# Sample-side value products of the forgetting attention and the memory attention: probabilities become the stationary operand, with row staging buffers and a transpose back

A Trainium2 kernel in raw Bass, reviewed for correctness before it was run.

## The reference

~~~python
import jax, jax.numpy as jnp
from jax import lax
import numpy as np
D_MODEL = 1024
BATCH = 1
SEQ = 256
DEPTH = 1
DEC_BATCH = 8
DEC_SEQ = 16
PAST_LEN = 512
CHUNK = 64
Q_BLOCK = 128
N_MEM = 256
EPS = 1e-6
NEG_INF = -1e30
FOX_HEADS = 8
FOX_HEAD_DIM = 64
FOX_WIDTH = FOX_HEADS * FOX_HEAD_DIM
FOX_SCALE = FOX_HEAD_DIM ** -0.5
FORGET_BIAS_INIT = 2.0
MLA_HEADS = 8
MLA_NOPE = 64
MLA_ROPE = 32
MLA_V = 64
MLA_Q_LORA = 256
MLA_KV_LORA = 256
MLA_SCALE = (MLA_NOPE + MLA_ROPE) ** -0.5
ROPE_BASE = 10000.0
X_HEADS = 4
X_HEAD_DIM = 128
X_WIDTH = X_HEADS * X_HEAD_DIM
X_SCALE = X_HEAD_DIM ** -0.5
N_EXPERTS = 32
TOP_K = 4
EXPERT_FF = D_MODEL
SWIGLU_LIMIT = 7.0
SWIGLU_ALPHA = 1.702
MOE_BLOCK = 128
IN_SIZES = (FOX_WIDTH, FOX_WIDTH, FOX_WIDTH, FOX_HEADS, MLA_Q_LORA, MLA_KV_LORA, MLA_ROPE, D_MODEL, D_MODEL)
IN_DIM = 3 * FOX_WIDTH + FOX_HEADS + MLA_Q_LORA + MLA_KV_LORA + MLA_ROPE + 2 * D_MODEL
kernel_name = 'hybrid_fox_mla_moe_streaming_step'
def rmsnorm(x, g):
    xf = x.astype(jnp.float32)
    y = xf * lax.rsqrt(jnp.mean(xf * xf, axis=-1, keepdims=True) + EPS)
    return (y * g.astype(jnp.float32)).astype(x.dtype)
def rope(x, pos):
    half = x.shape[-1] // 2
    inv_freq = ROPE_BASE ** (-jnp.arange(half, dtype=jnp.float32) / half)
    ang = pos.astype(jnp.float32)[:, None] * inv_freq[None, :]
    ang = ang.reshape((ang.shape[0],) + (1,) * (x.ndim - 3) + (half,))
    cos, sin = jnp.cos(ang), jnp.sin(ang)
    xf = x.astype(jnp.float32)
    x1, x2 = xf[..., :half], xf[..., half:]
    return jnp.concatenate([x1 * cos - x2 * sin, x2 * cos + x1 * sin], axis=-1).astype(x.dtype)
def split_points():
    pts, acc = [], 0
    for s in IN_SIZES[:-1]:
        acc += s
        pts.append(acc)
    return pts
def mixer_inputs(h, pos, p):
    B, T = h.shape[:2]
    z = h @ p['w_in']
    fq, fk, fv, f_logit, q_c, kv_c, k_r, g_a, g_b = jnp.split(z, split_points(), axis=-1)
    fq = fq.reshape(B, T, FOX_HEADS, FOX_HEAD_DIM)
    fk = fk.reshape(B, T, FOX_HEADS, FOX_HEAD_DIM)
    fv = fv.reshape(B, T, FOX_HEADS, FOX_HEAD_DIM)
    logf = jax.nn.log_sigmoid((f_logit + p['b_f']).astype(jnp.float32))
    q = (rmsnorm(q_c, p['g_q']) @ p['w_uq']).reshape(B, T, MLA_HEADS, MLA_NOPE + MLA_ROPE)
    q_nope = q[..., :MLA_NOPE]
    q_rope = rope(q[..., MLA_NOPE:], pos)
    q_lat = jnp.einsum('bthn,chn->bthc', q_nope, p['w_uk'])
    ckv = rmsnorm(kv_c, p['g_kv'])
    krope = rope(k_r, pos)
    return fq, fk, fv, logf, q_lat, q_rope, ckv, krope, jax.nn.sigmoid(g_a), jax.nn.sigmoid(g_b)
def fox_attend(q, k, v, cum_q, cum_k, qpos, kpos):
    s = jnp.einsum('bqhd,bkhd->bhqk', q, k).astype(jnp.float32) * FOX_SCALE
    s = s + jnp.swapaxes(cum_q, 1, 2)[..., :, None] - jnp.swapaxes(cum_k, 1, 2)[..., None, :]
    mask = kpos[None, :] <= qpos[:, None]
    pr = jax.nn.softmax(jnp.where(mask, s, NEG_INF), axis=-1)
    return jnp.einsum('bhqk,bkhd->bqhd', pr.astype(v.dtype), v)
def mla_attend(q_lat, q_rope, ckv, krope, qpos, kpos):
    s = (jnp.einsum('bqhc,bkc->bhqk', q_lat, ckv) + jnp.einsum('bqhr,bkr->bhqk', q_rope, krope)).astype(jnp.float32) * MLA_SCALE
    mask = (kpos[None, :] // CHUNK) <= (qpos[:, None] // CHUNK)
    pr = jax.nn.softmax(jnp.where(mask, s, NEG_INF), axis=-1)
    return jnp.einsum('bhqk,bkc->bqhc', pr.astype(ckv.dtype), ckv)
def sweep_query_blocks(block_fn, seq_len):
    starts = jnp.arange(seq_len // Q_BLOCK, dtype=jnp.int32) * Q_BLOCK
    out = jnp.swapaxes(lax.map(block_fn, starts), 0, 1)
    return out.reshape((out.shape[0], seq_len) + out.shape[3:])
def qslice(a, s0):
    return lax.dynamic_slice_in_dim(a, s0, Q_BLOCK, axis=1)
def mixer_output(fox_o, mla_lat, g_fox, g_mla, p):
    B, T = fox_o.shape[:2]
    a = fox_o.reshape(B, T, FOX_WIDTH) @ p['w_o_fox']
    mla_o = jnp.einsum('bthc,chv->bthv', mla_lat, p['w_uv']).reshape(B, T, MLA_HEADS * MLA_V)
    b = mla_o @ p['w_o_mla']
    return (g_fox * a + g_mla * b) @ p['w_out']
def mem_kv(mem, p):
    B, M = mem.shape[:2]
    m = rmsnorm(mem, p['g_mem'])
    k = (m @ p['w_xk']).reshape(B, M, X_HEADS, X_HEAD_DIM)
    v = (m @ p['w_xv']).reshape(B, M, X_HEADS, X_HEAD_DIM)
    return k, v
def cross_attend(h, mk, mv, p):
    B, T = h.shape[:2]
    q = (h @ p['w_xq']).reshape(B, T, X_HEADS, X_HEAD_DIM)
    s = jnp.einsum('bthd,bmhd->bhtm', q, mk).astype(jnp.float32) * X_SCALE
    pr = jax.nn.softmax(s, axis=-1)
    o = jnp.einsum('bhtm,bmhd->bthd', pr.astype(mv.dtype), mv).reshape(B, T, X_WIDTH)
    return o @ p['w_xo']
def moe(h, p):
    T, D = h.shape
    logits = (h @ p['w_router']).astype(jnp.float32) + p['b_router'].astype(jnp.float32)
    top_val, top_idx = lax.top_k(logits, TOP_K)
    gate_w = jax.nn.softmax(top_val, axis=-1)
    n_assign = T * TOP_K
    flat_e = top_idx.reshape(-1).astype(jnp.int32)
    flat_tok = jnp.repeat(jnp.arange(T, dtype=jnp.int32), TOP_K)
    flat_w = gate_w.reshape(-1)
    order = jnp.argsort(flat_e)
    sorted_e = flat_e[order]
    counts = jnp.zeros((N_EXPERTS,), jnp.int32).at[flat_e].add(1)
    padded = (counts + MOE_BLOCK - 1) // MOE_BLOCK * MOE_BLOCK
    pad_end = jnp.cumsum(padded)
    pad_start = pad_end - padded
    grp_start = jnp.cumsum(counts) - counts
    dest = pad_start[sorted_e] + jnp.arange(n_assign, dtype=jnp.int32) - grp_start[sorted_e]
    n_blocks = -(-(n_assign + N_EXPERTS * (MOE_BLOCK - 1)) // MOE_BLOCK)
    n_rows = n_blocks * MOE_BLOCK
    row_tok = jnp.zeros((n_rows,), jnp.int32).at[dest].set(flat_tok[order])
    row_w = jnp.zeros((n_rows,), jnp.float32).at[dest].set(flat_w[order])
    block_e = jnp.minimum(jnp.searchsorted(pad_end, jnp.arange(n_blocks, dtype=jnp.int32) * MOE_BLOCK, side='right'), N_EXPERTS - 1)
    xb = h[row_tok].reshape(n_blocks, MOE_BLOCK, D)
    def expert_block(args):
        xblk, e = args
        gu = xblk @ p['w_gu'][e] + p['b_gu'][e]
        gate = jnp.minimum(gu[..., :EXPERT_FF], SWIGLU_LIMIT)
        up = jnp.clip(gu[..., EXPERT_FF:], -SWIGLU_LIMIT, SWIGLU_LIMIT)
        glu = gate * jax.nn.sigmoid(gate * SWIGLU_ALPHA)
        return ((up + 1.0) * glu) @ p['w_down'][e] + p['b_down'][e]
    yb = lax.map(expert_block, (xb, block_e)).reshape(n_rows, D)
    y = jnp.zeros((T, D), jnp.float32).at[row_tok].add(yb.astype(jnp.float32) * row_w[:, None])
    return y.astype(h.dtype)
def residual_tail(x, mix, mk, mv, p):
    x = x + mix
    x = x + cross_attend(rmsnorm(x, p['g_x']), mk, mv, p)
    h = rmsnorm(x, p['g_ffn'])
    B, T, D = h.shape
    return x + moe(h.reshape(B * T, D), p).reshape(B, T, D)
def prompt_layer(x, mem, p):
    S = x.shape[1]
    pos = jnp.arange(S, dtype=jnp.int32)
    h = rmsnorm(x, p['g_mix'])
    fq, fk, fv, logf, q_lat, q_rope, ckv, krope, g_a, g_b = mixer_inputs(h, pos, p)
    cum = jnp.cumsum(logf, axis=1)
    def fox_block(s0):
        qpos = s0 + jnp.arange(Q_BLOCK, dtype=jnp.int32)
        return fox_attend(qslice(fq, s0), fk, fv, qslice(cum, s0), cum, qpos, pos)
    def mla_block(s0):
        qpos = s0 + jnp.arange(Q_BLOCK, dtype=jnp.int32)
        return mla_attend(qslice(q_lat, s0), qslice(q_rope, s0), ckv, krope, qpos, pos)
    fox_o = sweep_query_blocks(fox_block, S)
    mla_lat = sweep_query_blocks(mla_block, S)
    mix = mixer_output(fox_o, mla_lat, g_a, g_b, p)
    mk, mv = mem_kv(mem, p)
    x = residual_tail(x, mix, mk, mv, p)
    return x, fk, fv, logf, ckv, krope, mk, mv
def sample_layer(x, c_fk, c_fv, c_logf, c_ckv, c_krope, c_mk, c_mv, p):
    past, T = c_fk.shape[1], x.shape[1]
    qpos = past + jnp.arange(T, dtype=jnp.int32)
    kpos = jnp.arange(past + T, dtype=jnp.int32)
    h = rmsnorm(x, p['g_mix'])
    fq, fk, fv, logf, q_lat, q_rope, ckv, krope, g_a, g_b = mixer_inputs(h, qpos, p)
    k_all = jnp.concatenate([c_fk.astype(fk.dtype), fk], axis=1)
    v_all = jnp.concatenate([c_fv.astype(fv.dtype), fv], axis=1)
    cum = jnp.cumsum(jnp.concatenate([c_logf.astype(jnp.float32), logf], axis=1), axis=1)
    fox_o = fox_attend(fq, k_all, v_all, cum[:, past:], cum, qpos, kpos)
    ckv_all = jnp.concatenate([c_ckv.astype(ckv.dtype), ckv], axis=1)
    krope_all = jnp.concatenate([c_krope.astype(krope.dtype), krope], axis=1)
    mla_lat = mla_attend(q_lat, q_rope, ckv_all, krope_all, qpos, kpos)
    mix = mixer_output(fox_o, mla_lat, g_a, g_b, p)
    x = residual_tail(x, mix, c_mk.astype(x.dtype), c_mv.astype(x.dtype), p)
    return x, fk, fv, logf, ckv, krope
def setup_inputs(seed: int = 0) -> dict:
    key = jax.random.key(seed)
    ks = jax.random.split(key, 40)
    f32 = jnp.float32
    def nrm(i, shape, scale=1.0):
        return scale * jax.random.normal(ks[i], shape, f32)
    def gain(i, shape):
        return 1.0 + 0.05 * jax.random.normal(ks[i], shape, f32)
    L = DEPTH
    return {
        'x_prompt': nrm(0, (BATCH, SEQ, D_MODEL)),
        'x_sample': nrm(1, (DEC_BATCH, DEC_SEQ, D_MODEL)),
        'mem_prompt': nrm(2, (BATCH, N_MEM, D_MODEL)),
        'cache_fox_k': nrm(3, (L, DEC_BATCH, PAST_LEN, FOX_HEADS, FOX_HEAD_DIM)),
        'cache_fox_v': nrm(4, (L, DEC_BATCH, PAST_LEN, FOX_HEADS, FOX_HEAD_DIM)),
        'cache_fox_logf': jax.nn.log_sigmoid(FORGET_BIAS_INIT + nrm(5, (L, DEC_BATCH, PAST_LEN, FOX_HEADS))),
        'cache_mla_ckv': nrm(6, (L, DEC_BATCH, PAST_LEN, MLA_KV_LORA)),
        'cache_mla_krope': nrm(7, (L, DEC_BATCH, PAST_LEN, MLA_ROPE)),
        'cache_mem_k': nrm(8, (L, DEC_BATCH, N_MEM, X_HEADS, X_HEAD_DIM)),
        'cache_mem_v': nrm(9, (L, DEC_BATCH, N_MEM, X_HEADS, X_HEAD_DIM)),
        'g_mix': gain(10, (L, D_MODEL)),
        'w_in': nrm(11, (L, D_MODEL, IN_DIM), D_MODEL ** -0.5),
        'b_f': FORGET_BIAS_INIT + nrm(12, (L, FOX_HEADS), 0.1),
        'g_q': gain(13, (L, MLA_Q_LORA)),
        'w_uq': nrm(14, (L, MLA_Q_LORA, MLA_HEADS * (MLA_NOPE + MLA_ROPE)), MLA_Q_LORA ** -0.5),
        'g_kv': gain(15, (L, MLA_KV_LORA)),
        'w_uk': nrm(16, (L, MLA_KV_LORA, MLA_HEADS, MLA_NOPE), MLA_KV_LORA ** -0.5),
        'w_uv': nrm(17, (L, MLA_KV_LORA, MLA_HEADS, MLA_V), MLA_KV_LORA ** -0.5),
        'w_o_fox': nrm(18, (L, FOX_WIDTH, D_MODEL), FOX_WIDTH ** -0.5),
        'w_o_mla': nrm(19, (L, MLA_HEADS * MLA_V, D_MODEL), (MLA_HEADS * MLA_V) ** -0.5),
        'w_out': nrm(20, (L, D_MODEL, D_MODEL), D_MODEL ** -0.5),
        'g_x': gain(21, (L, D_MODEL)),
        'g_mem': gain(22, (L, D_MODEL)),
        'w_xq': nrm(23, (L, D_MODEL, X_WIDTH), D_MODEL ** -0.5),
        'w_xk': nrm(24, (L, D_MODEL, X_WIDTH), D_MODEL ** -0.5),
        'w_xv': nrm(25, (L, D_MODEL, X_WIDTH), D_MODEL ** -0.5),
        'w_xo': nrm(26, (L, X_WIDTH, D_MODEL), X_WIDTH ** -0.5),
        'g_ffn': gain(27, (L, D_MODEL)),
        'w_router': nrm(28, (L, D_MODEL, N_EXPERTS), D_MODEL ** -0.5),
        'b_router': nrm(29, (L, N_EXPERTS), 0.01),
        'w_gu': nrm(30, (L, N_EXPERTS, D_MODEL, 2 * EXPERT_FF), D_MODEL ** -0.5),
        'b_gu': nrm(31, (L, N_EXPERTS, 2 * EXPERT_FF), 0.01),
        'w_down': nrm(32, (L, N_EXPERTS, EXPERT_FF, D_MODEL), EXPERT_FF ** -0.5),
        'b_down': nrm(33, (L, N_EXPERTS, D_MODEL), 0.01),
        'g_final': gain(34, (D_MODEL,)),
    }
def reference(x_prompt, x_sample, mem_prompt, cache_fox_k, cache_fox_v, cache_fox_logf, cache_mla_ckv,
              cache_mla_krope, cache_mem_k, cache_mem_v, g_mix, w_in, b_f, g_q, w_uq, g_kv, w_uk, w_uv,
              w_o_fox, w_o_mla, w_out, g_x, g_mem, w_xq, w_xk, w_xv, w_xo, g_ffn, w_router, b_router,
              w_gu, b_gu, w_down, b_down, g_final):
    xp, xs = x_prompt, x_sample
    pk, pv, pl, pc, pr, pmk, pmv = [], [], [], [], [], [], []
    sk, sv, sl, sc, sr = [], [], [], [], []
    for l in range(DEPTH):
        p = {'g_mix': g_mix[l], 'w_in': w_in[l], 'b_f': b_f[l], 'g_q': g_q[l], 'w_uq': w_uq[l],
             'g_kv': g_kv[l], 'w_uk': w_uk[l], 'w_uv': w_uv[l], 'w_o_fox': w_o_fox[l],
             'w_o_mla': w_o_mla[l], 'w_out': w_out[l], 'g_x': g_x[l], 'g_mem': g_mem[l],
             'w_xq': w_xq[l], 'w_xk': w_xk[l], 'w_xv': w_xv[l], 'w_xo': w_xo[l], 'g_ffn': g_ffn[l],
             'w_router': w_router[l], 'b_router': b_router[l], 'w_gu': w_gu[l], 'b_gu': b_gu[l],
             'w_down': w_down[l], 'b_down': b_down[l]}
        xp, fk, fv, lf, ck, kr, mk, mv = prompt_layer(xp, mem_prompt, p)
        pk.append(fk); pv.append(fv); pl.append(lf); pc.append(ck); pr.append(kr); pmk.append(mk); pmv.append(mv)
        xs, fk2, fv2, lf2, ck2, kr2 = sample_layer(xs, cache_fox_k[l], cache_fox_v[l], cache_fox_logf[l],
                                                   cache_mla_ckv[l], cache_mla_krope[l], cache_mem_k[l],
                                                   cache_mem_v[l], p)
        sk.append(fk2); sv.append(fv2); sl.append(lf2); sc.append(ck2); sr.append(kr2)
    y_prompt = rmsnorm(xp, g_final)
    y_sample = rmsnorm(xs, g_final)
    p_fox_k = jnp.stack(pk); p_fox_v = jnp.stack(pv); p_fox_logf = jnp.stack(pl)
    p_mla_ckv = jnp.stack(pc); p_mla_krope = jnp.stack(pr)
    p_mem_k = jnp.stack(pmk); p_mem_v = jnp.stack(pmv)
    s_fox_k = jnp.stack(sk); s_fox_v = jnp.stack(sv); s_fox_logf = jnp.stack(sl)
    s_mla_ckv = jnp.stack(sc); s_mla_krope = jnp.stack(sr)
    return (y_prompt, y_sample, p_fox_k, p_fox_v, p_fox_logf, p_mla_ckv, p_mla_krope, p_mem_k, p_mem_v,
            s_fox_k, s_fox_v, s_fox_logf, s_mla_ckv, s_mla_krope)
_drawn_inputs = setup_inputs
def setup_inputs(seed=0):
    import zlib
    import numpy as np
    out = dict(_drawn_inputs(seed))
    spreads = {}
    factors = {'g_q': 2.774, 'b_gu': 8.0, 'b_down': 8.0}
    for name, (base, spread) in spreads.items():
        noise = np.random.default_rng([zlib.crc32(name.encode()), seed]).standard_normal(out[name].shape)
        drawn = base * np.exp(spread * noise) if base else spread * noise
        out[name] = __import__('jax').numpy.asarray(drawn.astype(out[name].dtype))
    for name, factor in factors.items():
        out[name] = (out[name] * factor).astype(out[name].dtype)
    return out
~~~

## The kernel before

This version passed the check below.

Parts that the change does not touch are left out, as marked.

~~~python
from contextlib import ExitStack
import numpy as np
import concourse.bass as bass
from concourse import mybir
F32 = mybir.dt.float32
BF16 = mybir.dt.bfloat16
I32 = mybir.dt.int32
U32 = mybir.dt.uint32
ALU = mybir.AluOpType
ACT = mybir.ActivationFunctionType
X = mybir.AxisListType.X
P = 128
D = 1024
KD = D // P
NT = 3
TOK = NT * P
NB, NQ = 8, 16
PAST = 512
KT = PAST // P
H = 8
FW = 512
LORA = 256
ROPE = 32
QH = 96
XH, XD, MEM = 4, 128, 256
NE = 32
TOPK = 4
CAP = 64
OVER = 24
NBLK = NE + OVER
EPS = 1e-6
NEG = -1e30
FOX_SCALE = 64 ** -0.5
MLA_SCALE = 96 ** -0.5
X_SCALE = 128 ** -0.5
LIMIT, ALPHA = 7.0, 1.702
SLOT = 2048
NRING = 8
C_FQ, C_FK, C_FV, C_FL, C_QC, C_KV, C_KR, C_G = 0, 512, 1024, 1536, 1544, 1800, 2056, 2088
CONST = {}
# ... lines 41 to 46 left out
NCONST = _at
def constants():
# ... lines 49 to 54 left out
    strict = (p[:, None] < p[None, :]).astype(np.float32)
    put("ident", np.eye(P, dtype=np.float32))
    put("tri", np.concatenate([strict] * 3 + [incl] * 4 + [np.ones((P, P), np.float32)], 1))
    same = p[:, None] // NQ == p[None, :] // NQ
    put("blocktri", incl * same)
    put("causal", np.where(p[None, :] <= p[:, None], 0, NEG).astype(np.float32))
    put("chunk", np.where(p[None, :] // 64 <= p[:, None] // 64, 0, NEG).astype(np.float32))
    q = p % NQ
    j = np.arange(NQ)
    new = np.full((P, 15, NQ), NEG, np.float32)
    new[:, 7] = np.where(j[None, :] <= q[:, None], 0, NEG)
    put("foxnew", new)
    new = np.full((P, 15, NQ), NEG, np.float32)
    new[:, 7] = 0
    put("mlanew", new)
# ... lines 70 to 75 left out
    put("iota", np.tile(np.arange(64, dtype=np.float32), (P, 1)))
    put("i64", np.tile(64 * np.arange(64, dtype=np.float32), (P, 1)))
# ... lines 78 to 84 left out
def build(nc, d, out):
    ctx = ExitStack()
    with ctx:
        def sb(name, shape, dt=F32):
            return ctx.enter_context(nc.sbuf_tensor(name, shape, dt))
        def sem(name):
            return ctx.enter_context(nc.semaphore(name))
        ring = sb("ring", [P, 12, SLOT])
        low = ring[:, 8:11, :].rearrange("p s n -> p (s n)")
        gates = low.rearrange("p (n t) -> p n t", n=16)
        fk = low[:, 0:1536].rearrange("p (t n) -> p t n", t=NT)
        qc = low[:, 1536:2304].rearrange("p (t n) -> p t n", t=NT)
        qcT = low[:, 2304:3072].rearrange("p (c t) -> p c t", c=2)
        qnT = low[:, 3072:4608].rearrange("p (c t) -> p c t", c=4)
        qrope = low[:, 4608:5376].rearrange("p (t h r) -> p t h r", t=NT, r=ROPE)
        skT = [low[:, 3072 * i:3072 * i + 2048].rearrange("p (g s) -> p g s", g=4) for i in range(2)]
        scT = [low[:, 3072 * i + 2048:3072 * i + 3072].rearrange("p (c s) -> p c s", c=2) for i in range(2)]
        xkT = [low[:, 1024 * i:1024 * i + 1024].rearrange("p (h s) -> p h s", h=XH) for i in range(2)]
        prob = [ring[:, 11, 512 * i:512 * i + 512] for i in range(4)]
        sprob = [ring[:, 11, 640 * i:640 * i + 640] for i in range(3)]
        probTs = sb("probTs", [P, SLOT])
        probT = [probTs[:, 512 * i:512 * i + 512] for i in range(4)]
        sprobT = [probTs[:, 640 * i:640 * i + 640].rearrange("p (k m) -> p k m", k=5) for i in range(3)]
        ukT = probTs[:, 0:1024].rearrange("p (g c) -> p g c", g=4)
        con = sb("con", [P, NCONST])
        xr = sb("xr", [P, NT, D])
        xflat = xr[:, :, :].rearrange("p t n -> p (t n)")
        qpair = xflat[:, 0:1024].rearrange("p (b g m) -> p b g m", b=NB, g=4)
        qrS = xflat[0:ROPE, 1024:2048].rearrange("p (b h q) -> p b h q", b=NB, h=H)
        cumS = xflat[64:128, 2048:2688]
        sel8 = xflat[64:128, 1024:2048].rearrange("p (b m) -> p b m", b=NB)
        logfw = xflat[:, 2944:3008]
        hT = sb("hT", [P, KD, TOK])
        fqT = sb("fqT", [P, 4, TOK])
        fkT = sb("fkT", [P, 4, TOK])
        fv = sb("fv", [P, NT, FW])
        att = sb("att", [P, 2688])
        ckv = att[:, 0:768].rearrange("p (t n) -> p t n", t=NT)
        ckvT = att[:, 768:1536].rearrange("p (c t) -> p c t", c=2)
        krT = att[:, 1536:1920]
        qrT = att[:, 1920:2688].rearrange("p (c t) -> p c t", c=2)
        xn2 = low[:, 2048:5120].rearrange("p (t n) -> p t n", t=NT)
        qlf = sb("latent", [P, 2 * H * TOK])
        ql = qlf[:, 0:4096].rearrange("p (c h t) -> p c h t", c=2, h=H)
        qs = qlf[:, 4096:6144].rearrange("p (c b h q) -> p c b h q", c=2, b=NB, h=H)
        foxT = sb("foxT", [P, 4, TOK])
        mlaT = sb("mlaT", [P, 4, TOK])
        mlaf = mlaT[:, :, :].rearrange("p g t -> p (g t)")
        junk = probTs[:, 1024:2048]
        junk2 = low[:, 5376:5632]
        srT = [mlaf[0:ROPE, 512 * i:512 * i + 512] for i in range(2)]
        lgc = foxT[:, 0, 0:256].rearrange("p (k b h) -> p k b h", k=KT, b=NB)
        small = sb("small", [P, 160])
        memx = qlf[:, 0:2048].rearrange("p (t n) -> p t n", t=2)
        memT = qlf[:, 2048:4096].rearrange("p (k t) -> p k t", k=KD)
        mk = qlf[:, 4096:5120].rearrange("p (t n) -> p t n", t=2)
        mv = qlf[:, 5120:6144].rearrange("p (t n) -> p t n", t=2)
        mkTs = foxT[:, :, :].rearrange("p g t -> p (g t)")[:, 0:1024].rearrange("p (h s) -> p h s", h=XH)
        xqT, xoT = fqT, fkT
        xpair = fv[:, :, :].rearrange("p t n -> p (t n)")[:, 0:1024].rearrange("p (b h m) -> p b h m", b=NB, h=XH)
        cols = small[:, 0:64]
        bf_b = small[:, 64:72]
        br_b = small[:, 72:104]
        logf = small[:, 104:128].rearrange("p (t h) -> p t h", t=NT)
        gq_c = small[:, 128:130]
        gx_c = small[:, 130:138]
        gf_c = small[:, 138:146]
        gm_c = small[:, 146:154]
        gmem_c = sb("gmem_c", [P, KD])
        gkv_b = sb("gkv_b", [P, LORA])
        krope = sb("krope", [P, NT, ROPE])
        cumT = xflat[0:72, 2688:2944]
        wr = sb("wr", [P, KD, NE])
# ... lines 158 to 198 left out
        bstage = att[0:NE, 1536:2560]
        bmid = low[0:NE, 5120:5632].bitcast(BF16)
        pair_row = hT[:, 0:4, :]
        pair_gate = hT[:, 4:8, :]
# ... lines 203 to 206 left out
        psum = [ctx.enter_context(nc.psum_tensor(f"bank{i}", [P, 512], F32))[:, :] for i in range(8)]
        def cc(name, rows=P):
            a, n = CONST[name]
            return con[0:rows, a:a + n]
        ident = cc("ident")
        t0 = CONST["tri"][0]
        ones = con[:, t0 + 896:t0 + 1024]
        incl_ones = con[:, t0 + 768:t0 + 1024]
        x3_dram = nc.dram_tensor("x3_normed", [TOK, D], F32).ap()
# ... lines 216 to 281 left out
        def open_bank(pe, key):
# ... lines 283 to 285 left out
            return psum[n % 8]
        def full(key):
            return bank_full[groups[key] % 8]
        def free(key):
# ... lines 290 to 342 left out
        NPRE = len(stream)
# ... lines 344 to 348 left out
        GU_SLOT = [(NPRE + c) % NRING for c in range(KD)]
        GU_LOADS = [loads[s] for s in GU_SLOT]
        DOWN_SLOT = [8, 9, 10, 11]
# ... lines 352 to 364 left out
        UNITS = prompt_units("fox") + prompt_units("mla")
        XUNITS = prompt_units("mem")
        NU, NXU = len(UNITS), len(XUNITS)
        NLOADS = 9
        SU = 2 * NB
        LAG_T, LAG_V = 2, 3
        U_SAMPLE = NU
        U_MEM = NU + SU
        U_SMEM = NU + SU + NXU
        def width(kind, t):
            return 2 * P if kind == "mem" else P * (t + 1)
        S_COL = {}
# ... lines 377 to 384 left out
        def _(pe):
# ... lines 386 to 601 left out
            def turn_cache(b):
                s = arrived(pe, ("sk", b))
                k3 = kview(s, KT, FW)
                for g in range(4):
                    ps = open_bank(pe, ("skT", b, g))
                    for k in range(KT):
                        i = pe.transpose(ps[:, P * k:P * k + P], k3[:, k, P * g:P * g + P], ident)
                    done(i, ("skT", b, g))
                used_last(pe, i, ("sk", b))
                s = arrived(pe, ("sc", b))
                c3 = kview(s, KT, LORA)
                for c in range(2):
                    ps = open_bank(pe, ("scT", b, c))
                    for k in range(KT):
                        i = pe.transpose(ps[:, P * k:P * k + P], c3[:, k, P * c:P * c + P], ident)
                    done(i, ("scT", b, c))
                ps = open_bank(pe, ("srT", b))
                for k in range(KT):
                    i = pe.transpose(ps[0:ROPE, P * k:P * k + P],
                                     ring[:, s, 1024:1152].rearrange("p (k n) -> p k n", k=KT)[:, k, :], ident)
                done(i, ("srT", b))
            def sample_scores(b):
# ... lines 624 to 648 left out
                    mm(ps[:, :], lat[c], scT[b % 2][:, c, :], c == 0, False)
                i = mm(ps[:, :], rot, srT[b % 2], False, True)
                done(i, ("sS", 2 * b + 1))
            def sample_turn(n):
                pe.wait_ge(prob_ready, U_SAMPLE + n + 1)
                ps = open_bank(pe, ("sT", n))
                for k in range(KT):
                    i = pe.transpose(ps[:, P * k:P * k + P], sprob[n % 3][:, P * k:P * k + P], ident)
                done(i, ("sT", n))
                ps = open_bank(pe, ("sTn", n))
                i = pe.transpose(ps[:, 0:P], sprob[n % 3][:, 512:640], ident)
                done(i, ("sTn", n))
            def sample_values(n):
                b = n // 2
                pt = sprobT[n % 3]
                pe.wait_ge(free(("sT", n)), count(("sT", n)))
                pe.wait_ge(free(("sTn", n)), count(("sTn", n)))
                if n % 2 == 0:
                    s = arrived(pe, ("sv", b))
                    v3 = kview(s, KT, FW)
                    ps = open_bank(pe, ("sV", n))
                    for g in range(4):
                        for k in range(5):
                            v = v3[:, k, P * g:P * g + P] if k < KT else fv[:, 2, P * g:P * g + P]
                            i = mm(ps[:, 32 * g:32 * g + 32], v, pt[:, k, 32 * g:32 * g + 32], g == 0 and k == 0, k == 4)
                    done(i, ("sV", n))
                    used_last(pe, i, ("sv", b))
                else:
                    c3 = kview(place[("sc", b)] % NRING, KT, LORA)
                    ps = open_bank(pe, ("sV", n))
                    for c in range(2):
                        for k in range(5):
                            v = c3[:, k, P * c:P * c + P] if k < KT else ckv[:, 2, P * c:P * c + P]
                            i = mm(ps[:, P * c:P * c + P], v, pt[:, k, :], c == 0 and k == 0, k == 4)
                    done(i, ("sV", n))
                    used_last(pe, i, ("sc", b))
            pe.wait_ge(free("cumS"), count("cumS"))
            pe.wait_ge(free("cumN"), count("cumN"))
            turn_cache(0)
            for b in range(NB + 1):
                if b < NB:
                    sample_scores(b)
                if b >= 1:
                    for n in (2 * b - 2, 2 * b - 1):
                        sample_turn(n)
                if b + 1 < NB:
                    turn_cache(b + 1)
                if b >= 1:
                    for n in (2 * b - 2, 2 * b - 1):
                        sample_values(n)
            s = arrived(pe, "uv")
            uv = kview(s, 2, 512)
            pe.wait_ge(free(("sV", SU - 1)), count(("sV", SU - 1)))
            for g in range(4):
                ps = open_bank(pe, ("mo", g))
                for e in range(2):
                    for c in range(2):
                        h = 2 * g + e
                        o, w = ps[64 * e:64 * e + 64, :], uv[:, c, 64 * h:64 * h + 64]
                        mm(o[:, 0:256], w, ql[:, c, h, :], c == 0, c == 1)
                        i = mm(o[:, 256:TOK].rearrange("p (b q) -> p b q", q=NQ), w, qs[:, c, :, h, :], False, c == 1)
                done(i, ("mo", g))
            used_last(pe, i, "uv")
            for j in range(8):
                s = arrived(pe, ("g", j))
                for m in range(2):
                    i = project_T(("g", 2 * j + m), s, P * m, hT)
                used_last(pe, i, ("g", j))
            for g in range(4):
                pe.wait_ge(free(("mo", g)), count(("mo", g)))
            for j in range(2):
                for w, src in (("w_o_fox", foxT), ("w_o_mla", mlaT)):
                    arrived(pe, (w, j))
                for n in range(4):
                    for w, src in (("w_o_fox", foxT), ("w_o_mla", mlaT)):
                        s = place[(w, j)] % NRING
                        key = (w, 4 * j + n)
# ... lines 726 to 749 left out
            for t in range(2):
                for j in range(2):
                    pe.wait_ge(free(("xk", t, j)), count(("xk", t, j)))
            for h in range(XH):
                ps = open_bank(pe, ("mkT", h))
                for t in range(2):
                    i = pe.transpose(ps[:, P * t:P * t + P], mk[:, t, P * h:P * h + P], ident)
                done(i, ("mkT", h))
            rms_turn("xT", lambda t: (xn_ready, NT + 2 + t + 1), NT)
# ... lines 759 to 761 left out
            for j in range(2):
# ... lines 763 to 765 left out
                used_last(pe, i, ("xq", j))
            for h in range(XH):
                pe.wait_ge(free(("xq", h)), count(("xq", h)))
                pe.wait_ge(free(("mkT", h)), count(("mkT", h)))
# ... lines 770 to 773 left out
            def mem_turn(b):
                s = arrived(pe, ("cm", b))
                k3 = kview(s, 2, FW)
                for hh in range(2):
                    ps = open_bank(pe, ("cK", b, hh))
                    for h in range(2):
                        for k in range(2):
                            i = pe.transpose(ps[:, 256 * h + P * k:256 * h + P * k + P],
                                             k3[:, k, P * (2 * hh + h):P * (2 * hh + h) + P], ident)
                    done(i, ("cK", b, hh))
            def mem_scores(b):
                for hh in range(2):
                    pe.wait_ge(free(("cK", b, hh)), count(("cK", b, hh)))
                if b == 0:
                    pe.wait_ge(pairs_ready, 2)
                ps = open_bank(pe, ("cS", b))
                for h in range(XH):
                    i = mm(ps[32 * h:32 * h + 32, 0:MEM], xpair[:, b, h, :], xkT[b % 2][:, h, :], True, True)
                done(i, ("cS", b))
            def mem_probs(b):
                pe.wait_ge(prob_ready, U_SMEM + b + 1)
                ps = open_bank(pe, ("cT", b))
                for k in range(2):
                    i = pe.transpose(ps[:, P * k:P * k + P], prob[b % 4][:, P * k:P * k + P], ident)
                done(i, ("cT", b))
            def mem_values(b):
                pe.wait_ge(free(("cT", b)), count(("cT", b)))
                s = place[("cm", b)] % NRING
                v3 = ring[:, s, 1024:2048].rearrange("p (k n) -> p k n", k=2)
                ps = open_bank(pe, ("cV", b))
                for h in range(XH):
                    for k in range(2):
                        i = mm(ps[:, NQ * h:NQ * h + NQ], v3[:, k, P * h:P * h + P],
                               probT[b % 4][:, P * k + 32 * h:P * k + 32 * h + NQ], h == 0 and k == 0, k == 1)
                done(i, ("cV", b))
                used_last(pe, i, ("cm", b))
            mem_turn(0)
            for b in range(NB + 1):
                if b < NB:
                    mem_scores(b)
                if b + 1 < NB:
                    mem_turn(b + 1)
                if b >= 1:
                    mem_probs(b - 1)
                    mem_values(b - 1)
            pe.wait_ge(free(("cV", NB - 1)), count(("cV", NB - 1)))
            for j in range(2):
                s = arrived(pe, ("xo", j))
                for t in range(NT):
                    ps = open_bank(pe, ("xo", t, j))
                    for k in range(4):
                        i = mm(ps[:, :], xoT[:, k, P * t:P * t + P], kview(s, 4, 512)[:, k, :], k == 0, k == 3)
                    done(i, ("xo", t, j))
                used_last(pe, i, ("xo", j))
            rms_turn("rT", lambda t: (xn_ready, 2 * NT + 2 + t + 1), NT)
            for t in range(NT):
                for half in range(2):
                    pe.wait_ge(free(("rT", t, half)), count(("rT", t, half)))
                ps = open_bank(pe, ("lg", t))
                for k in range(KD):
                    i = mm(ps[:, 0:NE], hT[:, k, P * t:P * t + P], wr[:, k, :], k == 0, k == KD - 1)
                done(i, ("lg", t))
            pe.wait_ge(masks_ready, 1)
            ps = open_bank(pe, "rank")
            first = True
            for t in range(NT):
                mm(ps[:, NE * t:NE * t + NE], con[:, t0:t0 + P], chosen[:, t, :], first, t == 0)
# ... lines 841 to 851 left out
            for name, columns in (("pair_row", slotf), ("pair_gate", gatew)):
                for t in range(NT):
                    ps = open_bank(pe, (name, t))
                    for k in range(TOPK):
                        i = mm(ps[:, P * k:P * k + P], bc(columns[:, TOPK * t + k:TOPK * t + k + 1], [P, P]), ident,
                               k == 0, k == TOPK - 1)
                    done(i, (name, t))
# ... lines 859 to 861 left out
            def turn_rows():
                for k in range(KD):
                    i = pe.transpose(xTp[:, CAP * k:CAP * k + CAP], xg[:, P * k:P * k + P], ident[0:CAP, 0:CAP])
                i.then_inc(xT_full, 1)
            def add_shares(b, steps):
                if 0 in steps:
                    pe.wait_ge(share_ready, b + 1)
                for i in steps:
                    t, half = i // 2, i % 2
                    if i >= 3:
                        pe.wait_ge(shares_added, b * 6 + (i - 2))
                    o = slice(CAP * half, CAP * half + CAP)
                    mm(psum[5 + i % 3][:, :], share[o, P * t:P * t + P], ysb[o, :], True, True).then_inc(shares_full, 1)
            pe.wait_ge(blocks_ready, 1)
# ... lines 876 to 879 left out
            with pe.Fori(0, nblk) as b:
                pe.wait_ge(xT_ready, b + 1)
                for half in range(2):
                    o = slice(CAP * half, CAP * half + CAP)
                    mm(gate[o, :], sel, bias3[:, 512 * half:512 * half + 512], True, False)
                    mm(up[o, :], sel, bias3[:, 1024 + 512 * half:1536 + 512 * half], True, False)
# ... lines 886 to 917 left out
        def _(sp):
# ... lines 919 to 938 left out
            sp.wait_ge(bias_moved, 96)
            sp.wait_ge(full(("cT", NB - 1)), count(("cT", NB - 1)))
            sp.wait_ge(full(("rT", 2, 1)), count(("rT", 2, 1)))
            sp.wait_ge(scratch_written, 16)
            for c in range(4):
# ... lines 944 to 965 left out
        def _(pool):
# ... lines 967 to 985 left out
            put("fox_v", fv, fv_written)
            pool.wait_ge(full(("sS", SU - 1)), count(("sS", SU - 1)))
            pool.wait_ge(full(("mo", 3)), count(("mo", 3)))
            pool.dma_start(memx, d["mem_prompt"].rearrange("b (t p) n -> p (b t) n", p=P)).then_inc(mem_loaded, 16)
            pool.dma_start(xr[:, 0:2, :], d["x_prompt"].rearrange("b (t p) n -> p (b t) n", p=P)).then_inc(x_again, 16)
# ... lines 991 to 1050 left out
        def _(dve):
# ... lines 1052 to 1057 left out
            def take(key):
                dve.wait_ge(full(key), count(key))
                return bank(key)
            def give(ins, key):
# ... lines 1062 to 1133 left out
            dve.wait_ge(logf_ready, NT)
            v.tensor_copy(logfw.rearrange("p (b h) -> p b h", b=NB), bc(logf[:, 2:3, :], [P, NB, H])).then_inc(logf_wide, 1)
            for c in range(2):
                ps = take(("qcT", c))
# ... lines 1138 to 1160 left out
            for e in range(4):
                for c in range(2):
                    last = v.tensor_copy(qrS[:, :, 4 * c + e, :],
                                         qrT[32 * e:32 * e + 32, c, 256:384].rearrange("p (b q) -> p b q", q=NQ))
            last.then_inc(pairs_ready, 1)
            def part1(u, unit):
                kind, t, hs = unit
# ... lines 1168 to 1171 left out
                if kind != "mem":
                    if u >= 4:
                        dve.wait_ge(full(("T", u - 4)), count(("T", u - 4)))
                    a = CONST["z1" if kind == "fox" else "z2"][0]
                    mask = con[:, a + P * (1 - t):a + 2 * P]
# ... lines 1177 to 1198 left out
            def sample_part1(n):
# ... lines 1200 to 1203 left out
                if n >= 3:
                    dve.wait_ge(full(("sTn", n - 3)), count(("sTn", n - 3)))
                a = CONST["mlanew" if n % 2 else "foxnew"][0] + NQ * (7 - b)
                i = v.tensor_tensor(p[:, 512:640], new[:, P * (n % 2):P * (n % 2) + P], con[:, a:a + P], ALU.add)
# ... lines 1208 to 1224 left out
            def cache_out(b):
                if b >= 2:
                    dve.wait_ge(full(("sS", 2 * b - 3)), count(("sS", 2 * b - 3)))
                for g in range(2):
                    copy_out(("skT", b, g), skT[b % 2][:, g, :])
# ... lines 1230 to 1264 left out
            dve.wait_ge(free(("xq", 3)), count(("xq", 3)))
            v.tensor_copy(xpair[:, :, :, 0:NQ], xqT[:, :, 256:384].rearrange("p h (b q) -> p b h q", q=NQ)).then_inc(pairs_ready, 1)
            pipeline(XUNITS, U_MEM)
            def mem_part1(b):
# ... lines 1269 to 1280 left out
            def mem_out(b):
                if b >= 2:
                    dve.wait_ge(full(("cS", b - 2)), count(("cS", b - 2)))
                ps = take(("cK", b, 0))
                give(v.tensor_copy(xkT[b % 2][:, 0:2, :], ps[:, :].rearrange("p (h s) -> p h s", h=2)), ("cK", b, 0))
# ... lines 1286 to 1300 left out
            for t in range(NT):
# ... lines 1302 to 1312 left out
                if t < NT - 1:
                    link(last)
            last.then_inc(masks_ready, 1)
            for t in range(NT):
                dve.wait_ge(top_exp, t + 1)
# ... lines 1318 to 1346 left out
            for n in range(n12):
                last = v.tensor_scalar(pick[:, n, :], cc("iota"), inblk[:, n:n + 1], cc("tokid")[:, n // TOPK:n // TOPK + 1], ALU.is_equal, ALU.mult)
            last.then_inc(pick_ready, 1)
            link(v.tensor_tensor(o_cmp, bc(oincl.unsqueeze(1), [P, OVER, NE]), bc(cc("iota")[:, 0:OVER].unsqueeze(2), [P, OVER, NE]), ALU.is_le))
            link(v.tensor_reduce(bexp[:, NE:NBLK], o_cmp, X, ALU.add))
# ... lines 1352 to 1414 left out
        def _(act):
# ... lines 1416 to 1434 left out
            def take(key):
                act.wait_ge(full(key), count(key))
                return bank(key)
            def give(ins, key):
                ins.then_inc(free(key), 1)
            def copy_out(key, dst, n=None, rows=P):
                ps = take(key)
                give(a.copy(dst, ps[0:rows, 0:n] if n else ps), key)
# ... lines 1443 to 1471 left out
            for h in range(H):
                ps = take(("ql", h, 1))
                a.copy(ql[:, 1, h, :], ps[:, 0:256])
                give(a.copy(qs[:, 1, :, h, :], ps[:, 256:TOK].rearrange("p (b q) -> p b q", q=NQ)), ("ql", h, 1))
            for c in range(2):
                copy_out(("qrT", c), qrT[:, c, :], TOK)
            SCALES = {"fox": FOX_SCALE, "mla": MLA_SCALE, "mem": X_SCALE}
            def exps(u, unit):
# ... lines 1480 to 1482 left out
                act.wait_ge(score_max, u + 1)
                if kind == "mem" and u - 4 >= U_MEM:
                    act.wait_ge(full(turn_key(u - 4)), count(turn_key(u - 4)))
                for n in range(2):
                    dst = prob[u % 4][:, w * n:w * n + w]
                    src = bank(("S", u))[:, w * n:w * n + w] if kind == "mem" else dst
                    last = a.activation(dst, src, ACT.Exp, bias=nm[:, n:n + 1], scale=SCALES[kind], accum_out=sm[:, n:n + 1])
                last.then_inc(exp_done, 1)
                if kind == "mem":
                    act.wait_ge(exp_done, u + 1)
                    give(a.nop(), ("S", u))
            def probs_out(u, unit):
                kind, t, hs = unit
                n = 2 * width(kind, t)
                if u - 4 >= (0 if kind != "mem" else U_MEM):
                    act.wait_ge(full(("V", u - 4)), count(("V", u - 4)))
                copy_out(("T", u), probT[u % 4][:, 0:n], n)
            def values_out(u, unit):
                kind, t, hs = unit
                ps = take(("V", u))
                c = slice(P * t, P * t + P)
                if kind == "fox":
                    e, g = 64 * (hs[0] % 2), hs[0] // 2
                    last = a.copy(foxT[e:e + 64, g:g + 2, c], ps[e:e + 64, 0:256].rearrange("p (n q) -> p n q", n=2))
                elif kind == "mla":
                    last = a.copy(ql[:, :, hs[0]::4, c], ps[:, :].rearrange("p (c n q) -> p c n q", c=2, n=2))
                else:
                    last = a.copy(xoT[:, hs[0]:hs[0] + 2, c], ps[:, 0:256].rearrange("p (n q) -> p n q", n=2))
                give(last, ("V", u))
            def pipeline(units, u0):
                n = len(units)
# ... lines 1514 to 1521 left out
            def cache_out(b):
                if b >= 2:
                    act.wait_ge(full(("sS", 2 * b - 3)), count(("sS", 2 * b - 3)))
                for g in range(2, 4):
                    copy_out(("skT", b, g), skT[b % 2][:, g, :])
                copy_out(("scT", b, 1), scT[b % 2][:, 1, :])
                copy_out(("srT", b), srT[b % 2], 512, ROPE)
            def sample_exps(n):
                u = U_SAMPLE + n
                mx, nm, sm, rc, m1 = softmax_cols(u)
                act.wait_ge(score_max, u + 1)
                p = sprob[n % 3]
                sc = MLA_SCALE if n % 2 else FOX_SCALE
                give(a.activation(p[:, 0:512], bank(("sS", n))[:, :], ACT.Exp, bias=nm[:, 0:1], scale=sc, accum_out=sm[:, 0:1]), ("sS", n))
                a.activation(p[:, 512:640], p[:, 512:640], ACT.Exp, bias=nm[:, 0:1], scale=sc, accum_out=sm[:, 1:2]).then_inc(exp_done, 1)
            def sample_probs_out(n):
                if n >= 3:
                    act.wait_ge(full(("sV", n - 3)), count(("sV", n - 3)))
                ps = take(("sT", n))
                give(a.copy(sprobT[n % 3][:, 0:4, :], ps[:, :].rearrange("p (k m) -> p k m", k=4)), ("sT", n))
                copy_out(("sTn", n), sprobT[n % 3][:, 4, :], P)
            def sample_values_out(n):
                b = n // 2
                c = slice(256 + NQ * b, 256 + NQ * b + NQ)
                ps = take(("sV", n))
                if n % 2:
                    last = a.copy(qs[:, :, b, :, :], ps[:, 0:256].rearrange("p (c h q) -> p c h q", c=2, h=H))
                else:
                    pair = ps[:, 0:P].rearrange("p (g m) -> p g m", g=4)
                    a.copy(foxT[0:64, :, c], pair[0:64, :, 0:NQ])
                    last = a.copy(foxT[64:128, :, c], pair[64:128, :, NQ:2 * NQ])
                give(last, ("sV", n))
            act.wait_ge(fk_written, 32)
            cache_out(0)
            for b in range(NB + 1):
                if b < NB:
                    sample_exps(2 * b)
                    sample_exps(2 * b + 1)
                if b >= 1:
                    for n in (2 * b - 2, 2 * b - 1):
                        sample_probs_out(n)
                if b + 1 < NB:
                    cache_out(b + 1)
                if b >= 1:
                    for n in (2 * b - 2, 2 * b - 1):
                        sample_values_out(n)
            for g in range(4):
                copy_out(("mo", g), mlaT[:, g, :], TOK)
            for n in range(16):
                ps = take(("g", n))
                give(a.activation(gates[:, n, :], ps[:, 0:TOK], ACT.Sigmoid), ("g", n))
                act.wait_ge(free(("g", n)), count(("g", n)))
                a.nop().then_inc(gates_ready, 1)
                if n == KD:
                    act.wait_ge(mem_loaded, 16)
                    for t in range(2):
                        squares(NT + t, memx[:, t, :])
            def mem_rows_out(w, m):
                for j in range(2):
                    for t in range(2):
                        copy_out((w, t, j), m[:, t, 256 * j:256 * j + 256], 256)
            mem_rows_out("xk", mk)
            for t in range(NT):
                act.wait_ge(free(("out", t, 3)), count(("out", t, 3)))
                squares(NT + 2 + t, xr[:, t, :])
            mem_rows_out("xv", mv)
            for h in range(XH):
                copy_out(("mkT", h), mkTs[:, h, :], MEM)
            for h in range(XH):
                copy_out(("xq", h), xqT[:, h, :], TOK)
            pipeline(XUNITS, U_MEM)
            def mem_out(b):
                if b >= 2:
                    act.wait_ge(full(("cS", b - 2)), count(("cS", b - 2)))
                ps = take(("cK", b, 1))
                give(a.copy(xkT[b % 2][:, 2:4, :], ps[:, :].rearrange("p (h s) -> p h s", h=2)), ("cK", b, 1))
            def mem_exps(b):
                u = U_SMEM + b
                mx, nm, sm, rc, _ = softmax_cols(u)
                act.wait_ge(score_max, u + 1)
                act.wait_ge(full(turn_key(u - 4)), count(turn_key(u - 4)))
                give(a.activation(prob[b % 4][:, 0:MEM], bank(("cS", b))[:, 0:MEM], ACT.Exp, bias=nm[:, 0:1], scale=X_SCALE,
                                  accum_out=sm[:, 0:1]), ("cS", b))
                act.wait_ge(free(("cS", b)), count(("cS", b)))
                a.nop().then_inc(exp_done, 1)
            def mem_probs_out(b):
                key = ("V", U_MEM + b) if b < 4 else ("cV", b - 4)
                act.wait_ge(full(key), count(key))
                copy_out(("cT", b), probT[b % 4][:, 0:256], 256)
            def mem_values_out(b):
                ps = take(("cV", b))
                c = slice(256 + NQ * b, 256 + NQ * b + NQ)
                give(a.copy(xoT[:, :, c], ps[:, 0:64].rearrange("p (h q) -> p h q", h=XH)), ("cV", b))
            mem_out(0)
            for b in range(NB + 1):
                if b < NB:
                    mem_exps(b)
                if b + 1 < NB:
                    mem_out(b + 1)
                if b >= 1:
                    mem_probs_out(b - 1)
                    mem_values_out(b - 1)
            for t in range(NT):
                act.wait_ge(free(("xo", t, 1)), count(("xo", t, 1)))
                squares(2 * NT + 2 + t, xr[:, t, :])
            for t in range(NT):
                act.wait_ge(top_shift, t + 1)
                a.activation(top8[:, t, 0:TOPK], top8[:, t, 0:TOPK], ACT.Exp, bias=ntop[:, t:t + 1],
                             accum_out=esum[:, t:t + 1]).then_inc(top_exp, 1)
            act.wait_ge(fv_written, 32)
            act.dma_start(gfin, bc(d["g_final"].unsqueeze(0), [P, D])).then_inc(gfin_loaded, 16)
            act.wait_ge(blocks_ready, 1)
            nblk = act.value_load(blocks_i[0:1, 0:1], min_val=NE, max_val=NBLK)
            aTp, yp = psum[3], psum[4]
            a.nop().then_inc(y_copied, 1)
            act.wait_ge(y_copied, 1)
            with act.Fori(0, nblk) as b:
                act.wait_ge(gate_clipped, b + 1)
                a.activation(sS, gS, ACT.Sigmoid, scale=ALPHA).then_inc(gate_sig, 1)
                act.wait_ge(actT_full, b + 1)
                a.copy(actT, aTp[:, :].rearrange("p (k t) -> p k t", t=CAP)).then_inc(actT_ready, 1)
                act.wait_ge(ring_used[DOWN_SLOT[3]], b + 1)
                a.copy(ysb, yp[:, :]).then_inc(y_copied, 1)
            for t in range(NT):
                act.wait_ge(shares_added, nblk * 6 + (2 * t + 2))
                squares(3 * NT + 2 + t, xr[:, t, :])
_INS = ["x_prompt", "x_sample", "mem_prompt", "cache_fox_k", "cache_fox_v", "cache_fox_logf", "cache_mla_ckv",
# ... lines 1649 to 1651 left out
_OUTS = [("y_prompt", (1, 256, 1024)), ("y_sample", (8, 16, 1024)), ("p_fox_k", (1, 1, 256, 8, 64)),
# ... lines 1653 to 1656 left out
def kernel(**inputs):
# ... lines 1658 to 1662 left out
    ins = {name[3:]: nc.dram_tensor(name, a.shape, F32, kind="ExternalInput").ap() for name, a in arrays.items()}
    outs = {name: nc.dram_tensor(name, shape, F32, kind="ExternalOutput").ap() for name, shape in _OUTS}
# ... lines 1665 to 1668 left out
~~~

## The change

For each sample, the value products of the forgetting attention and of the memory cross-attention are turned round. A 32-column slice of the transposed probabilities is now stationary, a 128-wide slice of the values streams past it, and the four head groups fill the four 32-partition strips of one bank. ScalarE copies the resulting rows into a double-buffered SBUF strip, and TensorE transposes them back once per sample. ScalarE then scatters the result into `foxT` or `xoT` as before. The memory loop gains one trip so that the transpose back runs behind the next sample's scores.

~~~diff
--- before.py
+++ after.py
@@ -132,8 +132,10 @@
         mlaf = mlaT[:, :, :].rearrange("p g t -> p (g t)")
         junk = probTs[:, 1024:2048]
         junk2 = low[:, 5376:5632]
         srT = [mlaf[0:ROPE, 512 * i:512 * i + 512] for i in range(2)]
+        fox_rows = [mlaf[:, 1024 + P * i:1024 + P * i + P] for i in range(2)]
+        mem_rows = [low[:, 2048 + P * i:2048 + P * i + P] for i in range(2)]
         lgc = foxT[:, 0, 0:256].rearrange("p (k b h) -> p k b h", k=KT, b=NB)
         small = sb("small", [P, 160])
         memx = qlf[:, 0:2048].rearrange("p (t n) -> p t n", t=2)
         memT = qlf[:, 2048:4096].rearrange("p (k t) -> p k t", k=KD)
@@ -666,12 +668,12 @@
                 if n % 2 == 0:
                     s = arrived(pe, ("sv", b))
                     v3 = kview(s, KT, FW)
                     ps = open_bank(pe, ("sV", n))
-                    for g in range(4):
-                        for k in range(5):
+                    for k in range(5):
+                        for g in range(4):
                             v = v3[:, k, P * g:P * g + P] if k < KT else fv[:, 2, P * g:P * g + P]
-                            i = mm(ps[:, 32 * g:32 * g + 32], v, pt[:, k, 32 * g:32 * g + 32], g == 0 and k == 0, k == 4)
+                            i = mm(ps[32 * g:32 * g + 32, 0:P], pt[:, k, 32 * g:32 * g + 32], v, k == 0, k == 4)
                     done(i, ("sV", n))
                     used_last(pe, i, ("sv", b))
                 else:
                     c3 = kview(place[("sc", b)] % NRING, KT, LORA)
@@ -681,8 +683,12 @@
                             v = c3[:, k, P * c:P * c + P] if k < KT else ckv[:, 2, P * c:P * c + P]
                             i = mm(ps[:, P * c:P * c + P], v, pt[:, k, :], c == 0 and k == 0, k == 4)
                     done(i, ("sV", n))
                     used_last(pe, i, ("sc", b))
+            def turn_back(key, rows, source):
+                pe.wait_ge(free(source), count(source))
+                ps = open_bank(pe, key)
+                done(pe.transpose(ps[:, 0:P], rows, ident), key)
             pe.wait_ge(free("cumS"), count("cumS"))
             pe.wait_ge(free("cumN"), count("cumN"))
             turn_cache(0)
             for b in range(NB + 1):
@@ -695,8 +701,9 @@
                     turn_cache(b + 1)
                 if b >= 1:
                     for n in (2 * b - 2, 2 * b - 1):
                         sample_values(n)
+                    turn_back(("sO", b - 1), fox_rows[b % 2], ("sV", 2 * b - 2))
             s = arrived(pe, "uv")
             uv = kview(s, 2, 512)
             pe.wait_ge(free(("sV", SU - 1)), count(("sV", SU - 1)))
             for g in range(4):
@@ -800,24 +807,26 @@
                 pe.wait_ge(free(("cT", b)), count(("cT", b)))
                 s = place[("cm", b)] % NRING
                 v3 = ring[:, s, 1024:2048].rearrange("p (k n) -> p k n", k=2)
                 ps = open_bank(pe, ("cV", b))
-                for h in range(XH):
-                    for k in range(2):
-                        i = mm(ps[:, NQ * h:NQ * h + NQ], v3[:, k, P * h:P * h + P],
-                               probT[b % 4][:, P * k + 32 * h:P * k + 32 * h + NQ], h == 0 and k == 0, k == 1)
+                for k in range(2):
+                    for h in range(XH):
+                        i = mm(ps[32 * h:32 * h + 32, 0:P], probT[b % 4][:, P * k + 32 * h:P * k + 32 * h + 32],
+                               v3[:, k, P * h:P * h + P], k == 0, k == 1)
                 done(i, ("cV", b))
                 used_last(pe, i, ("cm", b))
             mem_turn(0)
-            for b in range(NB + 1):
+            for b in range(NB + 2):
                 if b < NB:
                     mem_scores(b)
+                if b >= 2:
+                    turn_back(("cO", b - 2), mem_rows[b % 2], ("cV", b - 2))
                 if b + 1 < NB:
                     mem_turn(b + 1)
-                if b >= 1:
+                if 1 <= b <= NB:
                     mem_probs(b - 1)
                     mem_values(b - 1)
-            pe.wait_ge(free(("cV", NB - 1)), count(("cV", NB - 1)))
+            pe.wait_ge(free(("cO", NB - 1)), count(("cO", NB - 1)))
             for j in range(2):
                 s = arrived(pe, ("xo", j))
                 for t in range(NT):
                     ps = open_bank(pe, ("xo", t, j))
@@ -1546,12 +1555,17 @@
                 ps = take(("sV", n))
                 if n % 2:
                     last = a.copy(qs[:, :, b, :, :], ps[:, 0:256].rearrange("p (c h q) -> p c h q", c=2, h=H))
                 else:
-                    pair = ps[:, 0:P].rearrange("p (g m) -> p g m", g=4)
-                    a.copy(foxT[0:64, :, c], pair[0:64, :, 0:NQ])
-                    last = a.copy(foxT[64:128, :, c], pair[64:128, :, NQ:2 * NQ])
+                    if b >= 2:
+                        act.wait_ge(full(("sO", b - 2)), count(("sO", b - 2)))
+                    last = a.copy(fox_rows[(b + 1) % 2], ps[:, 0:P])
                 give(last, ("sV", n))
+            def sample_outputs(b):
+                c = slice(256 + NQ * b, 256 + NQ * b + NQ)
+                pair = take(("sO", b))[:, 0:P].rearrange("p (g m) -> p g m", g=4)
+                a.copy(foxT[0:64, :, c], pair[0:64, :, 0:NQ])
+                give(a.copy(foxT[64:128, :, c], pair[64:128, :, NQ:2 * NQ]), ("sO", b))
             act.wait_ge(fk_written, 32)
             cache_out(0)
             for b in range(NB + 1):
                 if b < NB:
@@ -1564,8 +1578,9 @@
                     cache_out(b + 1)
                 if b >= 1:
                     for n in (2 * b - 2, 2 * b - 1):
                         sample_values_out(n)
+                    sample_outputs(b - 1)
             for g in range(4):
                 copy_out(("mo", g), mlaT[:, g, :], TOK)
             for n in range(16):
                 ps = take(("g", n))
@@ -1608,18 +1623,25 @@
                 key = ("V", U_MEM + b) if b < 4 else ("cV", b - 4)
                 act.wait_ge(full(key), count(key))
                 copy_out(("cT", b), probT[b % 4][:, 0:256], 256)
             def mem_values_out(b):
+                if b >= 2:
+                    act.wait_ge(full(("cO", b - 2)), count(("cO", b - 2)))
                 ps = take(("cV", b))
+                give(a.copy(mem_rows[b % 2], ps[:, 0:P]), ("cV", b))
+            def mem_outputs(b):
+                ps = take(("cO", b))
                 c = slice(256 + NQ * b, 256 + NQ * b + NQ)
-                give(a.copy(xoT[:, :, c], ps[:, 0:64].rearrange("p (h q) -> p h q", h=XH)), ("cV", b))
+                give(a.copy(xoT[:, :, c], ps[:, 0:P].rearrange("p (h m) -> p h m", h=XH)[:, :, 0:NQ]), ("cO", b))
             mem_out(0)
-            for b in range(NB + 1):
+            for b in range(NB + 2):
                 if b < NB:
                     mem_exps(b)
+                if b >= 2:
+                    mem_outputs(b - 2)
                 if b + 1 < NB:
                     mem_out(b + 1)
-                if b >= 1:
+                if 1 <= b <= NB:
                     mem_probs_out(b - 1)
                     mem_values_out(b - 1)
             for t in range(NT):
                 act.wait_ge(free(("xo", t, 1)), count(("xo", t, 1)))
~~~

## The check

The check is the build for the chip, then a run in the instruction-level simulator with its race detector on. The run must end, and the outputs must be finite and agree with the reference within bounds. The ways it can end:

A. it passes
B. a data race: two accesses to the same memory (SBUF, PSUM or DRAM) that nothing orders, a PSUM bank conflict among them
C. a semaphore race: a wait that different increments can meet, or an increment or clear that is not ordered with a wait and can change what the wait sees
D. deadlock or hang: instructions wait on each other for ever, whether the build finds the cycle, the simulator stops, or the run times out
E. NaN or inf turns up in an output or on the way
F. wrong values: finite, but they differ from the reference by more than the check allows
G. a read of memory that was never written or still holds another tile's data, or an access out of bounds
H. the build refuses the kernel: no space, an operand or instruction that the hardware rules do not allow, or a check of the builder such as low-precision accumulation
I. the chip stops the program with an error

## The review, before the run

**PSUM accumulation (least trusted at first sight).** Four groups are now open at once in one bank. Each starts with `k == 0` on its own strip `ps[32 * g:32 * g + 32, 0:P]`. The Trainium skill's PSUM page says a first matmul clears written bits only in the bank and the quadrants it writes. So the start at g=1 leaves g=0's bits set, and k=1..4 accumulate. The expert loop already keeps `gate[o, :]` open on two partition halves of one bank. `mem_scores` already writes 32-row strips from a `[128, 32]` stationary operand, so the operand form is proven. All 128 rows and 128 columns are written before ScalarE reads `ps[:, 0:P]`.

**Layout.** Fox row 32g+16e+q, column 64e'+d becomes, after the transpose, partition 64e'+d, column 32g+16e+q. `pair[0:64, :, 0:NQ]` and `pair[64:128, :, NQ:2 * NQ]` select e = e', as before. Memory row 32h+q becomes column 32h+q, and `[:, :, 0:NQ]` drops the padding. The padded rows were already scored, exponentiated and transposed in the passing version, so they are finite.

**`fox_rows`.** It holds `mlaf` columns 1024–1279, while `srT` ends at 1024 on partitions 0–31. ScalarE writes index `(b + 1) % 2` for sample b. TensorE in trip b+1 reads `fox_rows[b % 2]` of that trip's counter, which is the same buffer. The read waits for `free(("sV", 2b-2))`, given by that copy. The rewrite waits for `full(("sO", b - 2))`. The later `mo` copies into `mlaT` follow `take(("sO", 7))`.

**`mem_rows`.** It holds `low` columns 2048–2303. `xkT` ends at 2048, prob is in slot 11, and `bmid` starts at 5120. It overlaps `xn2`. The `xT` transposes of `xn2` finish before the xq products that ScalarE consumes. The next `xn2` write follows xo, which follows the wait for `free(("cO", NB - 1))`. The w_down load into slot 9 waits for `full(("rT", 2, 1))`. Parities agree: the write uses b%2 and the read in trip b+2 uses b%2. The rewrite waits for `full(("cO", b - 2))`.

**Bank rotation, sample phase.** Taking three score banks per trip, a full trip opens 17 groups instead of 16.
- `sO` is the 17th and waits for the 9th, `skT(b+1, 1)`, which VectorE frees in `cache_out` without needing `sO`.
- The next trip's first group waits for `skT 2`, and its eighth waits for the previous `sO`, which ScalarE frees at the end of its trip.
- ScalarE runs exps, probabilities, cache, values, outputs, in TensorE's order, so there is no cycle.
- Last trip: `sO7` waits for `sV13`, already freed.

**Bank rotation, memory phase.** A steady trip opens cS, cO, cK, cK, cT, cV.
- `cO(b-2)` waits for `cV(b-3)`, cK0 for `cS(b-1)`, cK1 for `cO(b-3)`, cT and cV for the cK pair of b. All are freed at least one trip earlier.
- `turn_back` in trip b needs `cV(b-2)`, which ScalarE frees at the end of trip b-1.
- Ten trips on both engines give cO 0..7 exactly once each, and probs/values run for b = 1..8.

**Counts.** Each new group has one `done` and one `give`. Eight groups are added in each phase, so every later group, and the expert loop's fixed banks, keep their bank modulo 8.

**Visibility.** The w_o_fox products need the last `foxT` write. It precedes the `mo` copies on ScalarE, whose frees TensorE waits on. `xoT` is covered by `free(cO 7)`. `used_last` still records the last group that reads the slot.

**Numerics.** The addends and k order per element are unchanged. The extra fp32 transpose is the kind used throughout.

The remaining doubt is omitted code: another alias of the `mlaT` tail or of `low` columns 2048–2303 in these windows, or a bank table fixed in advance. The visible `open_bank` use, with groups numbered as TensorE is traced, speaks against the latter.

A 0.88, B 0.04, C 0.01, D 0.02, E 0.01, F 0.02, G 0.01, H 0.01, I 0.00.

Forecast: A.

## The result

The version passed the check.

## Why

The pass agrees with a hand trace of the visible lines. No earlier try and no run with a part left out is shown, so every slip named below was not run.

**Start flags.** Before the change, the four groups of a bank lay on the same partitions in different columns, so one start, `g == 0 and k == 0`, served the bank. Now group g lies on partitions 32g to 32g+31, and each strip starts itself: `mm(ps[32 * g:32 * g + 32, 0:P], pt[:, k, 32 * g:32 * g + 32], v, k == 0, k == 4)`. A start clears bits only in the quadrants it writes, so the start at g=1 leaves the sum at g=0 alone. The old flag would have left strips 1 to 3 without a start, adding to old bank contents wherever the bits were set.

**Full strips.** The memory product now takes `probT[b % 4][:, P * k + 32 * h:P * k + 32 * h + 32]`. At the old width of `NQ`, 16 partitions of each strip would not have been written by this product, and `a.copy(mem_rows[b % 2], ps[:, 0:P])` reads all 128. The scatter drops the padding with `[:, :, 0:NQ]`.

**Fox buffer parity.** ScalarE writes sample b to `fox_rows[(b + 1) % 2]`. In trip b+1 TensorE calls `turn_back(("sO", b - 1), fox_rows[b % 2], ("sV", 2 * b - 2))` with its own counter, which selects the same buffer. Writing `b % 2` instead would have made the transpose read the other buffer.

**Order on the buffers.** The transpose waits for `free(source)`, which the copy into the buffer gives. Before the rewrite, `full(("sO", b - 2))` or `full(("cO", b - 2))` must have arrived. ScalarE has already met it through `take` in `sample_outputs` or `mem_outputs`, so these two waits repeat an order that exists.

**Ends of the loops.** TensorE and ScalarE both run `range(NB + 2)` in the memory phase. `cO` is opened and given in trips 2 to 9, once for each sample. The output projection waits for `free(("cO", NB - 1))`. The old wait on `cV` would have let it read `xoT` before the last scatter, a race. On the fox side, the `mo` copies follow `sample_outputs(7)` on ScalarE, and TensorE waits for their frees before the `w_o_fox` products.

**Bank rotation.** In the memory phase a steady trip opens six groups. `cO(b-2)` takes the bank of `cV(b-3)`, and the second `cK` takes that of `cO(b-3)`. Both are freed before ScalarE needs anything from the new group. Each phase adds eight groups, so later groups keep their banks modulo 8.

**Aliases.** `fox_rows` begins at `mlaf` column 1024, where `srT` ends. `mem_rows` begins at `low` column 2048, where `xkT` ends, and overlaps `xn2`, which has no transposes pending in this window.

What stays open: the pass does not show which wait was needed, nor how much slack the rotation has. Some uses of `low`, `mlaf` and the score groups are in omitted lines, so for them the passed check as a whole is the evidence.

## On a chip

The Trainium skill, "PSUM — Partial Sum Buffer", reports measurements on trn2 that starts clear bits per bank and quadrant, and that groups in different quadrants of one bank are independent, which is what the new layout needs. Nothing shown measures this kernel on a chip, so its numerical error, its timing and any gain from the new operand order are not run.

## The review in hindsight

The forecast was right. The deciding step was "So the start at g=1 leaves g=0's bits set, and k=1..4 accumulate", backed by a precedent in the version that passed: `gate[o, :]` open on two partition halves. The 32-row strips of `mem_scores` are a precedent for the operand form alone, since each is a single matmul with `True, True`. The parity check of `fox_rows` across two different loop counters and the bank rotation worked out group by group closed the other serious suspicions.

Three points are weaker than they read. The count of 17 groups rests on "Taking three score banks per trip", and those lines are left out; the review does mark this as taken. The sentence that the w_down load into slot 9 waits for `full(("rT", 2, 1))` joins a visible wait to loads whose body is left out. The review also treats the rewrite waits on `sO` and `cO` as the guards, although ScalarE's own `take` of the same group comes earlier and already orders the rewrite. None of these alters the conclusion.

## What to carry to other kernels

When a matmul's operands are swapped so that groups move from columns to partition strips of one bank, work out the start flags again: unless the region is memset to 0 first and no matmul takes a start, groups open at once on the same partitions of a bank, in disjoint columns, take one start, on the first matmul issued there, while quadrants which that matmul does not write need a start too, on the first matmul issued in them. Check that the strips together write every row the evacuation reads. When a staging buffer is added, compare the writer's and the reader's parity with real sample numbers, move the consumer's final wait to the new last writer, and recount the bank rotation.
